# A change to a kernel

A Trainium2 kernel in raw Bass. Each change is traced through the code before it is run; then its result is given, and at the end why.

## The inputs

From the reference program:

~~~python
D_MODEL = 1024
BATCH = 1
SEQ = 512
DEPTH = 2
GRID_W = 64
CTX_LEN = 256
HEAD_DIM = 64
N_Q_HEADS = 8
N_KV_HEADS = 2
Q_GROUP = N_Q_HEADS // N_KV_HEADS
ATTN_W = N_Q_HEADS * HEAD_DIM
KV_W = N_KV_HEADS * HEAD_DIM
POOL_WINDOWS = (2, 4, 8, 16)
N_POOL_GROUPS = len(POOL_WINDOWS)
POOL_W = D_MODEL // 2
POOL_GROUP_W = POOL_W // N_POOL_GROUPS
CONV_W = D_MODEL // 2
CONV_K = 31
N_BRANCHES = 3
Q_END = ATTN_W
K_END = Q_END + KV_W
V_END = K_END + KV_W
P_END = V_END + POOL_W
C_END = P_END + 2 * CONV_W
IN_W = C_END + N_BRANCHES * D_MODEL
D_FF = -(-8 * D_MODEL // (3 * 256)) * 256
Q_BLOCK = 128
ROPE_THETA = 10000.0
EPS = 1e-6
kernel_name = 'hybrid_gqa_pool_conformer_prefix_dit'
_drawn_inputs = setup_inputs
def setup_inputs(seed: int = 0) -> dict:
    key = jax.random.key(seed)
    ks = jax.random.split(key, 32)
    f32 = jnp.float32
    D = D_MODEL
    def nrm(k, shape, scale):
        return jax.random.normal(k, shape, f32) * scale
    return {
        'x': nrm(ks[0], (BATCH, SEQ, D), 1.0),
        'c': nrm(ks[1], (BATCH, D), 1.0),
        'ctx': nrm(ks[2], (BATCH, CTX_LEN, D), 1.0),
        'c_ctx': nrm(ks[3], (D,), 1.0),
        'w_ada': nrm(ks[4], (DEPTH, D, 6 * D), 0.5 * D ** -0.5),
        'b_ada': nrm(ks[5], (DEPTH, 6 * D), 0.01),
        'g_pre1': 1.0 + nrm(ks[6], (DEPTH, D), 0.05),
        'g_post1': 1.0 + nrm(ks[7], (DEPTH, D), 0.05),
        'g_pre2': 1.0 + nrm(ks[8], (DEPTH, D), 0.05),
        'g_post2': 1.0 + nrm(ks[9], (DEPTH, D), 0.05),
        'w_in': nrm(ks[10], (DEPTH, D, IN_W), D ** -0.5),
        'q_norm': 1.0 + nrm(ks[11], (DEPTH, HEAD_DIM), 0.05),
        'k_norm': 1.0 + nrm(ks[12], (DEPTH, HEAD_DIM), 0.05),
        'w_attn_o': nrm(ks[13], (DEPTH, ATTN_W, D), ATTN_W ** -0.5),
        'pool_w': nrm(ks[14], (DEPTH, N_POOL_GROUPS, POOL_GROUP_W, POOL_GROUP_W), POOL_GROUP_W ** -0.5),
        'pool_scale': 1.0 + nrm(ks[15], (DEPTH, POOL_W), 0.05),
        'w_pool_o': nrm(ks[16], (DEPTH, POOL_W, D), POOL_W ** -0.5),
        'conv_dw': nrm(ks[17], (DEPTH, CONV_K, CONV_W), CONV_K ** -0.5),
        'conv_b': nrm(ks[18], (DEPTH, CONV_W), 0.01),
        'conv_ln_g': 1.0 + nrm(ks[19], (DEPTH, CONV_W), 0.05),
        'conv_ln_b': nrm(ks[20], (DEPTH, CONV_W), 0.01),
        'w_conv_o': nrm(ks[21], (DEPTH, CONV_W, D), CONV_W ** -0.5),
        'w_out': nrm(ks[22], (DEPTH, D, D), D ** -0.5),
        'w_ffn_in': nrm(ks[23], (DEPTH, D, 2 * D_FF), D ** -0.5),
        'w_ffn_out': nrm(ks[24], (DEPTH, D_FF, D), D_FF ** -0.5),
    }
def setup_inputs(seed=0):
    import zlib
    import numpy as np
    out = dict(_drawn_inputs(seed))
    spreads = {}
    factors = {'ctx': 4.27,
     'b_ada': 2.752,
     'g_post1': 2.727,
     'g_post2': 2.798,
     'q_norm': 8.0,
     'k_norm': 8.0,
     'pool_scale': 3.311,
     'conv_b': 8.0,
     'conv_ln_g': 4.166,
     'conv_ln_b': 28.013}
    for name, (base, spread) in spreads.items():
        noise = np.random.default_rng([zlib.crc32(name.encode()), seed]).standard_normal(out[name].shape)
        drawn = base * np.exp(spread * noise) if base else spread * noise
        out[name] = __import__('jax').numpy.asarray(drawn.astype(out[name].dtype))
    for name, factor in factors.items():
        out[name] = (out[name] * factor).astype(out[name].dtype)
    return out
~~~

## The kernel

This version passes the check below. Parts that the changes do not touch are left out, as marked.

~~~python
from contextlib import ExitStack
import numpy as np
import concourse.bass as bass
from concourse import mybir
F32 = mybir.dt.float32
F32R = mybir.dt.float32r
ACT = mybir.ActivationFunctionType
ALU = mybir.AluOpType
AX = mybir.AxisListType
P = 128
D = 1024
KT = D // P
CTX, LAT = 256, 512
T = CTX + LAT
LAYERS = 2
HD = 64
HEADS = 8
KV = 2
EPS = 1e-6
BR = 4
# ... lines 21 to 24 left out
FT = D_FF // P
GROUPS = (8, 8, 6)
# ... lines 27 to 33 stand in the diff
    FF_IN.append(_s)
# ... lines 35 to 50 stand in the diff
V_QN, V_KN, V_PS, V_DW = 80, 81, 82, 86
V_CB = V_DW + BR * TAPS
V_LG, V_LB = V_CB + BR, V_CB + 2 * BR
# ... lines 54 to 56 left out
TT = T // P
# ... lines 58 to 60 left out
GC, GL = HALF, HALF + CTX + HALF
GW = GL + LAT + HALF
CW = GW - 2 * HALF
# ... lines 64 to 73 stand in the diff
    return 8
def build(nc, io, known):
    noted = {}
    class Tally:
        def __init__(self, name):
            self.name, self.sem, self.n = name, ctx.enter_context(nc.semaphore(name)), 0
            tallies[name] = self
        def up(self, *name):
            self.n += 1
            if name:
                assert name not in noted, name
                noted[name] = (self.name, self.n)
            return self.sem, 1
        def ago(self, back=0):
            return self.sem, max(self.n - back, 1)
    tallies = {}
    def seen(*name):
        if name not in known:
            assert not known, name
            return tallies["rounded"].sem, 1
        tally, value = known[name]
        return tallies[tally].sem, value
    ctx = ExitStack()
    with ctx:
# ... lines 98 to 107 left out
        x, pt0h, pt0l, cg, cacc, ct, ml = overlay(
            "region_x", 4 * BR * (GW + CW) + 32,
            [("x", [KT, T], F32)],
            [("pt0h", [6, LAT], F32R), ("pt0l", [6, LAT], F32R)],
            [("conv_in", [BR, GW], F32), ("conv_acc", [BR, CW], F32)],
            [("conv_norm", [BR, T], F32)],
            [("merged_l", [KT, T], F32R)])
        pt1h, pt1l, acc, ada_first = overlay(
            "region_acc", 4 * KT * T,
            [("pt1h", [6, LAT], F32R), ("pt1l", [6, LAT], F32R)],
            [("acc", [KT, T], F32)],
            [("ada_first", [ADA_SLOTS, KT * P], F32)])
# ... lines 120 to 134 left out
        hh, hl, y_tmp = overlay(
            "region_h", 2 * half,
            [("h_h", [KT, T], F32R), ("h_l", [KT, T], F32R)],
            [("y_tmp", [6, T], F32)])
        gsq, xgy, gsq_sum, xgy_sum = y_tmp[:, 0:2], y_tmp[:, 2:4], y_tmp[:, 4], y_tmp[:, 5]
# ... lines 140 to 142 left out
        t1, t2, t3 = (sb(n, [800]) for n in ("t1", "t2", "t3"))
# ... lines 144 to 148 left out
        gain = sb("gain", [LAYERS, 4, KT, 2])
# ... lines 150 to 152 left out
        ps = ctx.enter_context(nc.psum_tensor("ps", [P, 8, 512], F32))
        psf = ps[:].rearrange("p b n -> p (b n)")
        A = [psf[:, 0:1024], psf[:, 1024:2048]]
        B = psf[:, 2048:3072]
        O = psf[:, 3072:3584]
        DD = psf[:, 3584:4096]
        OD, ODs = psf[:, 3072:4096], (O, DD)
# ... lines 160 to 172 left out
        x_loaded = [sem(f"x_loaded{k}") for k in range(KT)]
        rounded, split, used = Tally("rounded"), sem("split"), sem("used")
        ada_sum = Tally("ada_sum")
        ada_dot = Tally("ada_dot")
        pe_done = Tally("pe_done")
        act_tmp = Tally("act_tmp")
        act_hi = Tally("act_hi")
        act_out = Tally("act_out")
        dve_tmp = Tally("dve_tmp")
# ... lines 182 to 187 left out
        def chunks(lo):
            return ([(0, CTX, 1)] if lo == 0 else []) + [(CTX, T, 0)]
        def at(w, c0, c1):
            return w[:, 256 + c0:256 + c1]
# ... lines 192 to 227 left out
        def key_rows(ap, unit):
            h, q0, nk, q, nq, b = unit
# ... lines 230 to 236 stand in the diff
            return ns[:, (0, 1, 4, 5)[k % 4]]
        def norm_tile(n):
# ... lines 239 to 277 left out
        def _(pool):
# ... lines 279 to 289 left out
            def x_times(ly, st, lo, j):
                x_old = xm if st == "post1" else x
                if st == "post1":
                    pool.wait_ge(x_loaded[j], 16 * (ly + 2))
                pool.wait_ge(*seen("gy", ly, st, j))
                if j >= 2:
                    pool.wait_ge(*seen("vadd", ly, st, j - 2))
                out = xgy[:, j % 2, lo:T] if j else xgy_sum[:, lo:T]
                nc.gpsimd.tensor_tensor(out, x_old[:, j, lo:T], acc[:, j, lo:T], ALU.mult).then_inc(
                    *pool_norm.up("xgy", ly, st, j))
            def add_x(ly, st, lo, k):
                x_old = xm if st == "post1" else x
                if st == "post1":
                    pool.wait_ge(x_loaded[k], 16 * (ly + 2))
                pool.wait_ge(*seen("rt", ly, st, k))
                nc.gpsimd.tensor_tensor(x[:, k, lo:T], x_old[:, k, lo:T], acc[:, k, lo:T], ALU.add).then_inc(
                    *pool_norm.up("x", ly, st, k))
# ... lines 307 to 318 left out
            for ly in range(LAYERS):
                lo = lo_of(ly)
                for j in range(KT):
# ... lines 322 to 329 stand in the diff
                    for j in range(KT):
# ... lines 331 to 340 stand in the diff
                    split_run(at_s, LAYERS * SLABS)
                    for k in pool_last:
                        add_x(ly, "post2", lo, k)
        @block.tensor
        def _(pe):
            last_use = {}
            def take(w, *name):
# ... lines 348 to 354 stand in the diff
                    pe.wait_ge(split, s + 1)
# ... lines 356 to 361 stand in the diff
                                    at(out, c0, c1), w[:, s % RING, b * P:(b + 1) * P], m[:, kt, c0:c1],
                                    start=(kt == 0 and n == 0), stop=(kt == n_k - 1 and n == 2))
                        kt += 1
                    ins.then_inc(used, 1)
            def gemm_pair(outs, slabs, k_ready, cols):
                n_k, kt = sum(nb for _, _, nb in slabs), 0
# ... lines 368 to 392 left out
                    ins = nc.tensor.matmul(at(B if w == "B" else OD, c0, c1), mat, src(c0, c1), start=True, stop=True)
                ins.then_inc(*pe_done.up(*name))
            def token_sums(src, lo, kind, start=True, stop=True):
                for t in range(lo // P, TT):
                    first, last = t == lo // P, t == TT - 1
                    ins = nc.tensor.matmul(token_sum(kind, TOK[kind] + t, 1), src[:, t * P:(t + 1) * P], ones[:, 0:1],
                                           start=start and first, stop=stop and last)
                return ins
# ... lines 401 to 406 left out
            def spread(lo, kind, *name, heads=1, w="B"):
# ... lines 408 to 413 left out
                        ins = nc.tensor.matmul(at(B if w == "B" else OD, t * P, (t + 1) * P)[h * rows:(h + 1) * rows],
                                               token_rs[:, c:c + 1].to_broadcast([P, rows]), ident,
                                               start=True, stop=True)
                ins.then_inc(*pe_done.up("spread", *name))
            def square_sum(ly, st, lo, k):
                pe.wait_ge(*seen("sq2", ly, st, k))
                ins = token_sums(square(k), lo, st, start=(k == 0), stop=(k == KT - 2))
                ins.then_inc(*pe_done.up("sqsum", ly, st, k))
                noted[("stat", ly, st)] = noted[("sqsum", ly, st, k)]
# ... lines 423 to 437 stand in the diff
                shift_tile(k)
                shift_tile(k + 1)
                square_sum(0, "pre1", 0, k)
            pe.wait_ge(*seen("free", "ada", 0, 0))
            for ly in range(LAYERS):
                s0 = ly * SLABS
                lo = lo_of(ly)
                cols, full = chunks(lo), chunks(0)
# ... lines 446 to 534 left out
                for j in range(1, BR):
                    s = s0 + S_CONV + 2 * j
                    take(0, "cgate", ly, j)
                    gemm(A[0], [(s, 8)], hh, hl, cols)
# ... lines 539 to 561 stand in the diff
                    if j == 4:
                        pe.wait_ge(*seen("cqsum", ly))
# ... lines 564 to 576 stand in the diff
                    for f in range(f0, f0 + nf):
                        s = s0 + FF_IN[g] + 2 * (f - f0)
# ... lines 579 to 586 left out
                        gemm(A[1], [(s + 1, 8)], hh, hl, cols)
                    s = s0 + FF_OUT[g]
# ... lines 589 to 595 stand in the diff
        def _(act):
            nxt = [0]
# ... lines 598 to 608 left out
            def result_of(s):
                rounds(s + RING - 1)
                act.wait_ge(used, s + 1)
# ... lines 612 to 622 left out
            def h_high(ly, st, lo, shift, store=False):
                late, tile = lows_of(ly, st), norm_tile if (ly, st) == (0, "pre1") else scaled_tile
                for k in range(KT):
# ... lines 626 to 635 left out
                    if k in late:
                        act.wait_ge(*act_tmp.ago())
                        ins = nc.scalar.activation(hh[:, k, lo:T], t[:, lo:T], ACT.Copy)
                    ins.then_inc(*act_hi.up("hh", ly, st, k))
            def y_squares(ly, st, lo, j, src, scale):
                if j >= 2:
                    act.wait_ge(*seen("yadd", ly, st, j - 2))
                nc.scalar.activation((t1, t2)[j % 2][:, lo:T] if j else t3[:, lo:T], src, ACT.Square,
                                     scale=scale).then_inc(*act_tmp.up("ysq", ly, st, j))
# ... lines 645 to 651 stand in the diff
                ins.then_inc(*act_out.up("gsq", ly, st, j))
            def y_gained(ly, st, lo, j, src, which):
                if st == "post2":
# ... lines 655 to 660 stand in the diff
                ins.then_inc(*act_tmp.up("gy", ly, st, j))
            act.dma_start(cvec[:], io["c"]).then_inc(const_loaded, 16)
            act.dma_start(vec[:], io["vec"]).then_inc(const_loaded, 16)
            act.dma_start(const[:], io["const"]).then_inc(const_loaded, 16)
            for k in range(KT):
                act.dma_start(x[:, k, :], io["x"][:, k, :]).then_inc(x_loaded[k], 16)
            act.wait_ge(const_loaded, 16 * 3)
            nc.scalar.activation(silu_c[:], cvec[:], ACT.Tanh, scale=0.5).then_inc(*act_tmp.up("ctanh"))
# ... lines 669 to 672 left out
            for ly in range(LAYERS):
                s0 = ly * SLABS
# ... lines 675 to 769 left out
                def branch(b):
                    for j in range(KT):
                        s = s0 + (S_P0, S_P2)[b // 2] + 2 * j
                        result_of(s)
                        if j >= 2:
                            act.wait_ge(*seen("free", "value", ly, b, j - 2))
                        tt = (t1, t3)[j % 2]
                        nc.scalar.activation(tt[:, lo:T], at(A[0], lo, T), ACT.Tanh, scale=0.5).then_inc(
                            *act_out.up("free", "gate", ly, b, j))
                        rounds(s + RING)
                        if b == 2:
                            act.wait_ge(*seen("macc", ly, j))
                            nc.scalar.activation(mh[:, j, lo:T], acc[:, j, lo:T], ACT.Copy).then_inc(
# ... lines 783 to 790 stand in the diff
                            u0 = UC if s else UL
# ... lines 792 to 798 stand in the diff
                            u0 = UC if s else UL
                            ins = nc.scalar.activation(dh[:, c0:c1], d[:, u0:u0 + c1 - c0], ACT.Copy)
                        ins.then_inc(*act_hi.up("dh", ly, g))
                    else:
                        nc.scalar.activation(yph[:, g, lo:T], at(A[1], lo, T), ACT.Copy,
                                             scale=vec[:, ly, V_PS + g:V_PS + g + 1]).then_inc(
                            *act_hi.up("yph", ly, g))
                def ln_y():
                    act.wait_ge(*seen("taps", ly))
                    for j in range(BR):
                        for c0, c1, s in cols:
                            src = 0 if s or ly else GL - GC
# ... lines 811 to 821 left out
                def ln_act(j):
# ... lines 823 to 825 left out
                    nc.scalar.activation(ct[:, j, lo:T], ct[:, j, lo:T], ACT.Identity,
                                         scale=vec[:, ly, V_LG + j:V_LG + j + 1],
                                         bias=vec[:, ly, V_LB + j:V_LB + j + 1]).then_inc(*act_tmp.up())
                    act.wait_ge(*act_tmp.ago())
                    nc.scalar.activation(cacc[:, 2 + j % 2, lo:T], ct[:, j, lo:T], ACT.Tanh,
                                         scale=0.5).then_inc(*act_tmp.up("cth", ly, j))
                    act.wait_ge(*seen("cm", ly, j))
# ... lines 833 to 845 stand in the diff
                        ln_sq()
                    elif j == 3:
# ... lines 848 to 852 left out
                act.wait_ge(used, s0 + S_OUT)
                for k in range(KT):
                    act.dma_start(xm[:, k, lo:T], (io["x"] if ly == 0 else io["xs"])[:, k, lo:T]).then_inc(
                        x_loaded[k], 16)
                for j in range(KT):
                    result_of(s0 + S_OUT + j)
                    if j == 0:
# ... lines 860 to 868 stand in the diff
                f0 = 0
                for g, nf in enumerate(GROUPS):
# ... lines 871 to 882 left out
                    for j in range(KT):
                        result_of(s0 + FF_OUT[g] + j)
                        if g == 0:
                            nc.scalar.activation(acc[:, j, lo:T], at(A[j % 2], lo, T), ACT.Copy).then_inc(
                                *act_out.up("free", "ffo", ly, g, j))
                        elif g == 2:
                            act.wait_ge(*seen("free", "ffo", ly, g, j))
                            y_squares(ly, "post2", lo, j, acc[:, j, lo:T], 1.0)
                            if ly == 0:
                                y_gain_squares(ly, "post2", lo, j, acc[:, j, lo:T], 3)
                            y_gained(ly, "post2", lo, j, acc[:, j, lo:T], 3)
                rounds(s0 + SLABS + RING - 1)
                root("post2", TT, ly, "post2")
                if ly:
                    for k in range(KT):
                        act.wait_ge(*seen("x", ly, "post2", k))
# ... lines 899 to 901 left out
        def _(dve):
            v = nc.vector
            def link(ins, tally, *name):
                ins.then_inc(*tally.up(*name))
                dve.wait_ge(*tally.ago())
            def variance(kind, first, cols, n, *name):
                dve.wait_ge(*seen("stat", *name))
                c = TOK[kind] + first
                buf = token_rs[:, c:c + cols]
                link(v.tensor_scalar(buf, token_sum(kind, c, cols), 1.0 / n, EPS, ALU.mult, ALU.add), dve_tmp)
                link(v.reciprocal(buf, buf), dve_tmp, "var", *name)
# ... lines 913 to 934 left out
            def y_add(ly, st, lo, j):
                dve.wait_ge(*seen("ysq", ly, st, j))
                if j:
                    v.tensor_tensor(t3[:, lo:T], t3[:, lo:T], (t1, t2)[j % 2][:, lo:T], ALU.add).then_inc(
                        *dve_tmp.up("yadd", ly, st, j))
# ... lines 940 to 947 stand in the diff
                    noted[("vadd", ly, st, 0)] = noted[("xgy", ly, st, 0)]
# ... lines 949 to 963 stand in the diff
                    dve.wait_ge(*seen("gy", ly, st, KT - 1))
                v.tensor_tensor(acc[:, k, lo:T], acc[:, k, lo:T], at(B, lo, T), ALU.mult).then_inc(
# ... lines 966 to 978 stand in the diff
                dve.wait_ge(*seen("stat", *nxt))
                r = token_rs[:, TOK[st] + t0:TOK[st] + TT]
                old, new = x_sq[:, 0, t0:TT], x_sq[:, 1, t0:TT]
                link(v.tensor_tensor(new, token_sum("gsq", TOK["gsq"] + t0, n), r, ALU.mult), dve_tmp)
                link(v.scalar_tensor_tensor(out=new, in0=token_sum("xgy", TOK["xgy"] + t0, n), scalar=2.0, in1=new,
                                            op0=ALU.mult, op1=ALU.add), dve_tmp)
                link(v.tensor_tensor(new, new, r, ALU.mult), dve_tmp)
                link(v.tensor_tensor(old, old, new, ALU.add), dve_tmp)
# ... lines 987 to 1006 stand in the diff
                    for c0, c1, s in chunks(lo):
                        ins = v.scalar_tensor_tensor(
                            out=scaled_tile(k)[:, c0:c1], in0=x[:, k, c0:c1],
# ... lines 1010 to 1019 stand in the diff
            def last_residual(ly, st, lo):
                for k in range(KT):
                    post_scale(ly, st, lo, k)
                    if k not in pool_last:
                        dve.wait_ge(*dve_tmp.ago())
                        v.tensor_tensor(x[:, k, lo:T], x[:, k, lo:T], acc[:, k, lo:T], ALU.add).then_inc(
                            *dve_tmp.up("x", ly, st, k))
            def modulation(ly, g):
                m = mod[:, ly, 8 * g:8 * g + 8, :]
                b = vec[:, ly, V_BADA + 8 * g:V_BADA + 8 * g + 8]
                first = ly == 0 and g == 0
                if first:
                    dve.wait_ge(*seen("ada", 8 * g + 7))
                src = DD[:, 0:16].rearrange("p (t s) -> p t s", s=2) if first else m
# ... lines 1034 to 1056 left out
            def ada_step(*step):
                if step not in ADA_STEPS:
                    return
                for k in (ADA_STEPS[step][0], ADA_STEPS[step][0] + 1):
                    dve.wait_ge(ada_loaded[k % 2], 16 * ((k - ADA_START) // 2 + 1))
                    ada_dots(k, ada_raw[:, k % 2, :], OD)
                    if k % KT == KT - 1:
                        modulation(k // ADA, k % ADA // KT)
# ... lines 1065 to 1084 left out
            for ly in range(LAYERS):
# ... lines 1086 to 1177 left out
                for j in range(BR):
# ... lines 1179 to 1189 left out
                    dve.wait_ge(*dve_out.ago())
                    link(v.tensor_scalar(taps_of(ly, j), cg[:, j, a0:CW], vec[:, ly, V_DW + j * TAPS:V_DW + j * TAPS + 1],
                                         None, ALU.mult), dve_tap)
                    for t in range(1, FIRST):
# ... lines 1194 to 1200 stand in the diff
                                               op0=ALU.add, op1=ALU.mult).then_inc(*dve_out.up(*name))
                        return
# ... lines 1203 to 1210 left out
                for i in range(KT):
                    merge(0, i)
                    for t in range(3 - i % 2):
                        for j in range(BR):
                            dve.wait_ge(*dve_tap.ago(BR - 1))
                            shift = i // 2 * 5 + FIRST + 3 * (i % 2) + t
                            tap(j, shift, shift).then_inc(*dve_tap.up())
                dve.wait_ge(*dve_tap.ago())
                dve.wait_ge(*dve_out.ago())
                link(v.memset(t1[:, UC + CTX:UL], 0.0), dve_tmp, "taps", ly)
                if lo == 0:
# ... lines 1222 to 1228 stand in the diff
                                               scalar=vec[:, ly, V_PS + g:V_PS + g + 1], in1=yph[:, g, lo:T],
                                               op0=ALU.mult, op1=ALU.subtract).then_inc(
# ... lines 1231 to 1235 left out
                    src, e = t2, 1
                    for m in range(g):
# ... lines 1238 to 1242 left out
                        src = dst
# ... lines 1244 to 1292 left out
                for j in range(KT):
# ... lines 1294 to 1302 left out
                    elif j == 4:
                        ln_scale()
# ... lines 1305 to 1310 stand in the diff
                for j in range(KT):
# ... lines 1312 to 1318 stand in the diff
                    for f in range(f0, f0 + nf):
                        s = s0 + FF_IN[g] + 2 * (f - f0)
# ... lines 1321 to 1324 left out
                        dve.wait_ge(used, s + 2)
# ... lines 1326 to 1329 left out
                        v.tensor_tensor(midl[:, f - f0, lo:T], t3[:, lo:T], midh[:, f - f0, lo:T],
                                        ALU.subtract).then_inc(*dve_lo.up("midl", ly, f))
                        dve.wait_ge(*dve_lo.ago())
                        ada_step(ly, f"ffin{g}", f - f0)
                    f0 += nf
                    for j in range(KT):
                        if g:
                            dve.wait_ge(used, s0 + FF_OUT[g] + j + 1)
                            link(v.tensor_tensor(acc[:, j, lo:T], acc[:, j, lo:T], at(A[j % 2], lo, T), ALU.add),
                                 dve_out, "free", "ffo", ly, g, j)
                        if g < 2:
                            ada_step(ly, f"ffo{g}", j)
                        elif j:
                            y_add(ly, "post2", lo, j - 1)
# ... lines 1344 to 1352 stand in the diff
def program(nc, scratch, io):
    known = build(scratch[0], scratch[1], {})
    build(nc, io, known)
def slabs_of(l, w_in, w_attn_o, pool_w, w_pool_o, w_conv_o, w_out, w_ffn_in, w_ffn_out, out):
    q_end, v_end = HEADS * HD, HEADS * HD + 2 * KV * HD
    p_end = v_end + BR * P
    g_end = p_end + 2 * BR * P
    def put(s, w, cols, k0=0, k1=KT):
        n = k1 - k0
        out[s, :, 0:n * P] = w[k0 * P:k1 * P, cols:cols + P].reshape(n, P, P).transpose(1, 0, 2).reshape(P, n * P)
    for n, c in ((S_KV, q_end), (S_KV + 1, q_end + KV * HD)):
        put(n, w_in, c, 0, 4)
        put(n + 2, w_in, c, 4, 8)
    for j in range(BR):
# ... lines 1367 to 1381 stand in the diff
    for g, nf in enumerate(GROUPS):
        for f in range(nf):
# ... lines 1384 to 1456 left out
~~~

## The check

Each version is built for the chip and then run in the instruction-level simulator with its race detector on. The run must end, and the outputs must be finite and agree with the reference within bounds. A version can fail by a data race, a semaphore race, a deadlock, NaN or inf, wrong values, a read of memory that it has not written, or a refusal by the build. The simulator fills memory that was never written with NaN and refuses most reads of bytes that still belong to an earlier tile.

## Change 1, to the kernel above

~~~diff
--- before.py
+++ after.py
@@ -27,7 +27,7 @@
 RING = 4
 RAW = 2
 ADA = 48
-S_KV, S_Q, S_CONV, S_P0, S_POOL, S_P1, S_P2, S_OUT, S_FF = 0, 4, 8, 16, 32, 40, 56, 72, 80
+S_KV, S_Q, S_CONV, S_P0, S_POOL, S_P2, S_OUT, S_FF = 0, 4, 8, 16, 32, 56, 72, 80
 FF_IN, FF_OUT = [], []
 _s = S_FF
 for _n in GROUPS:
@@ -35,16 +35,19 @@
     FF_OUT.append(_s + 2 * _n)
     _s += 2 * _n + KT
 SLABS = _s
-POOL_ORDER = (("u", 3), ("u", 2), ("w", 3), ("u", 1), ("w", 2), ("u", 0), ("w", 1), ("w", 0))
+POOL_ORDER = (("u", 3), ("u", 2), ("w", 3), ("u", 1), ("w", 2), ("u", 0), ("w", 1), ("gate", 0), ("w", 0))
+POOL_ORDER += tuple(step for _j in range(KT - 1) for step in (("gate", _j + 1), ("value", _j))) + (("value", KT - 1),)
+S_STEP = {step: S_POOL + _n for _n, step in enumerate(POOL_ORDER)}
+POOL_BLOCKS = {"u": 8, "w": 1, "gate": 8, "value": 4}
 ADA_PE, ADA_START = KT, 2 * KT
 ADA_SLOTS = 6
 ADA_STEPS = {}
 for _phase, _slabs in (
-        ("p2", [S_P2 + 2 * _j for _j in range(KT)]), ("out", [S_OUT + _j for _j in range(4)]),
+        ("p1", {_j: S_STEP["gate", _j] for _j in (0, 3, 4, 7)}), ("p2", [S_P2 + 2 * _j for _j in range(KT)]),
         ("ffin0", [FF_IN[0] + 2 * _j for _j in range(GROUPS[0])]), ("ffo0", [FF_OUT[0] + _j for _j in range(6)]),
         ("ffin1", [FF_IN[1] + 2 * _j for _j in range(GROUPS[1])]),
         ("ffin2", [FF_IN[2] + 2 * _j for _j in range(GROUPS[2])])):
-    for _j, _slab in enumerate(_slabs):
+    for _j, _slab in (_slabs.items() if _phase == "p1" else enumerate(_slabs)):
         ADA_STEPS[(0, _phase, _j)] = (ADA_START + 2 * len(ADA_STEPS), _slab)
 assert ADA_START + 2 * len(ADA_STEPS) == LAYERS * ADA
 V_BADA, V_GPRE1, V_GPOST1, V_GPRE2, V_GPOST2 = 0, 48, 56, 64, 72
@@ -64,10 +67,10 @@
 UC, UL = 8, 8 + CTX + 8
 UW = UL + LAT + 8
 def slab_blocks(s):
-    if S_P0 <= s < S_POOL or S_P1 <= s < S_OUT:
+    if S_P0 <= s < S_POOL or S_P2 <= s < S_OUT:
         return 4 if s % 2 else 8
-    if S_POOL <= s < S_P1:
-        return 1 if POOL_ORDER[s - S_POOL][0] == "w" else 8
+    if S_POOL <= s < S_P2:
+        return POOL_BLOCKS[POOL_ORDER[s - S_POOL][0]]
     for g, n in enumerate(GROUPS):
         if FF_OUT[g] <= s < FF_OUT[g] + KT:
             return n
@@ -230,7 +233,7 @@
             n = q_tiles(unit) * P
             out = ap[:, 0:nk // P, q * n:(q + 1) * n]
             return out if n == P else out.rearrange("p k (r q) -> p k r q", q=P)
-        pool_lows, pool_lows_late, pool_last = (1, 3, 5), (5, 6, 7), (0, 2, 4, 6)
+        pool_lows, pool_lows_late, pool_last, pool_adds = (1, 3, 5), (5, 6, 7), (0, 2, 4, 6), (1, 2, 4, 5, 6)
         def lows_of(ly, st):
             return pool_lows if (ly, st) == (0, "pre1") else pool_lows_late
         def square(k):
@@ -322,8 +325,9 @@
                     stop = ly * SLABS + S_OUT + j + RING
                     split_run(at_s, stop)
                     at_s = stop
-                    x_times(ly, "post1", lo, j)
-                for k in range(0, KT, 2):
+                    if j < KT - 1:
+                        x_times(ly, "post1", lo, j)
+                for k in pool_adds:
                     add_x(ly, "post1", lo, k)
                 lows(ly, "pre2", lo)
                 if ly == 0:
@@ -331,10 +335,11 @@
                         stop = FF_OUT[2] + j + RING
                         split_run(at_s, stop)
                         at_s = stop
-                        x_times(ly, "post2", lo, j)
+                        if j < KT - 1:
+                            x_times(ly, "post2", lo, j)
                     split_run(at_s, SLABS + RING)
                     at_s = SLABS + RING
-                    for k in range(0, KT, 2):
+                    for k in pool_adds:
                         add_x(ly, "post2", lo, k)
                     lows(1, "pre1", 0)
                 else:
@@ -348,7 +353,7 @@
                 if w in last_use:
                     pe.wait_ge(*seen("free", *last_use[w]))
                 last_use[w] = name
-            def gemm(out, slabs, xh, xl, cols, k_ready=None):
+            def gemm(out, slabs, xh, xl, cols, k_ready=None, between=None):
                 kt = 0
                 n_k = sum(nb for _, nb in slabs)
                 for s, nb in slabs:
@@ -356,6 +361,8 @@
                     for b in range(nb):
                         if k_ready is not None:
                             pe.wait_ge(*k_ready(kt))
+                        if between is not None:
+                            between(kt)
                         for n, (w, m) in enumerate(((wh, xh), (wh, xl), (wl, xh))):
                             for c0, c1, _ in cols:
                                 ins = nc.tensor.matmul(
@@ -423,15 +430,26 @@
             def t_cols(t):
                 return lambda c0, c1: t[:, c0:c1]
             def renorm(ly, st, lo, nxt):
-                pe.wait_ge(*seen("ysum", ly, st))
-                token_sums(t3, lo, st).then_inc(*pe_done.up("stat", ly, st))
+                pe.wait_ge(*seen("ysq", ly, st, KT - 1))
+                token_sums(t2, lo, st, start=False).then_inc(*pe_done.up("stat", ly, st))
+                if nxt:
+                    pe.wait_ge(*seen("xgy", ly, st, KT - 1))
+                    token_sums(xgy[:, 1], lo, "xgy", start=False)
+                    pe.wait_ge(*seen("gsq", ly, st, KT - 1))
+                    token_sums(gsq[:, 1], lo, "gsq", start=False).then_inc(*pe_done.up("stat", *nxt))
                 spread(lo, st, ly, st)
                 if nxt:
-                    pe.wait_ge(*seen("usum", ly, st))
-                    token_sums(gsq_sum, lo, "gsq")
-                    pe.wait_ge(*seen("vsum", ly, st))
-                    token_sums(xgy_sum, lo, "xgy").then_inc(*pe_done.up("stat", *nxt))
                     spread(lo, nxt[1], *nxt, w="OD")
+            def early_sums(ly, st, lo, nxt, first):
+                def between(kt):
+                    if kt == first:
+                        pe.wait_ge(*seen("uadd" if nxt else "yadd", ly, st, KT - 2))
+                        token_sums(t3, lo, st, stop=False)
+                    elif kt == first + 1 and nxt:
+                        pe.wait_ge(*seen("vadd", ly, st, KT - 2))
+                        token_sums(gsq_sum, lo, "gsq", stop=False)
+                        token_sums(xgy_sum, lo, "xgy", start=False, stop=False)
+                return between
             pe.wait_ge(const_loaded, 16 * 3)
             pe.wait_ge(*seen("silu"))
             for k in range(0, KT, 2):
@@ -539,23 +557,28 @@
                     take(1, "cval", ly, j)
                     gemm(A[1], [(s + 1, 8)], hh, hl, cols)
                 def branch(b, xh, xl, j, ready=None):
-                    s = s0 + (S_P0, S_P1, S_P2)[b] + 2 * j
+                    s = s0 + (S_P0, None, S_P2)[b] + 2 * j
                     take(0, "gate", ly, b, j)
                     gemm(A[0], [(s, 8)], hh, hl, cols)
                     take(1, "value", ly, b, j)
                     gemm(A[1], [(s + 1, 4)], xh, xl, cols, None if j else ready)
+                def pool_gate(j):
+                    take(0, "gate", ly, 1, j)
+                    gemm(A[0], [(s0 + S_STEP["gate", j], 8)], hh, hl, cols)
+                def pool_product(g):
+                    take(1, "pout", ly, g)
+                    gemm(A[1], [(s0 + S_STEP["w", g], 1)], dh[:].rearrange("p (a t) -> p a t", a=1),
+                         dl[:].rearrange("p (a t) -> p a t", a=1), cols, k_ready=lambda k: seen("dl", ly, g))
                 for j in range(KT):
                     branch(0, oh, ol, j, lambda k: seen("ol", ly, k))
-                for n, (kind, g) in enumerate(POOL_ORDER):
-                    s = s0 + S_POOL + n
+                for kind, g in POOL_ORDER[:7]:
                     if kind == "u":
                         take(0, "pin", ly, g)
-                        gemm(A[0], [(s, 8)], hh, hl, cols)
+                        gemm(A[0], [(s0 + S_STEP["u", g], 8)], hh, hl, cols)
                     else:
-                        take(1, "pout", ly, g)
-                        gemm(A[1], [(s, 1)], dh[:].rearrange("p (a t) -> p a t", a=1),
-                             dl[:].rearrange("p (a t) -> p a t", a=1), cols,
-                             k_ready=lambda k: seen("dl", ly, g))
+                        pool_product(g)
+                pool_gate(0)
+                pool_product(0)
                 for j in range(KT):
                     if j == 2:
                         sums(ones, lambda c0, c1: cacc[:, 0, c0:c1], cols, ("cysum", ly), "cmu", ly)
@@ -564,13 +587,18 @@
                         token_sums(cacc[:, 0, :], lo, "conv").then_inc(*pe_done.up("stat", ly, "conv"))
                     if j == 5:
                         spread(lo, "conv", ly, "conv")
-                    branch(1, yph, ypl, j, lambda k: seen("ypl", ly, k))
+                    if j + 1 < KT:
+                        pool_gate(j + 1)
+                    take(1, "value", ly, 1, j)
+                    gemm(A[1], [(s0 + S_STEP["value", j], 4)], yph, ypl, cols,
+                         None if j else lambda k: seen("ypl", ly, k))
                 for j in range(KT):
                     branch(2, ych, ycl, j, lambda k: seen("ycl", ly, k))
                 for j in range(KT):
                     take(j % 2, "out", ly, j)
                     gemm(A[j % 2], [(s0 + S_OUT + j, 8)], mh, ml, cols,
-                         k_ready=(lambda k: seen("ml", ly, k)) if j == 0 else None)
+                         k_ready=(lambda k: seen("ml", ly, k)) if j == 0 else None,
+                         between=early_sums(ly, "post1", lo, True, 6) if j == KT - 1 else None)
                 renorm(ly, "post1", lo, (ly, "pre2"))
                 f0 = 0
                 for g, nf in enumerate(GROUPS):
@@ -589,7 +617,8 @@
                     for j in range(KT):
                         take(j % 2, "ffo", ly, g, j)
                         gemm(A[j % 2], [(s + j, nf)], midh, midl, cols,
-                             k_ready=(lambda k: seen("midl", ly, f0 + k)) if j == 0 else None)
+                             k_ready=(lambda k: seen("midl", ly, f0 + k)) if j == 0 else None,
+                             between=early_sums(ly, "post2", lo, ly == 0, 4) if g == 2 and j == KT - 1 else None)
                     f0 += nf
                 renorm(ly, "post2", lo, (1, "pre1") if ly == 0 else None)
         @block.scalar
@@ -645,7 +674,7 @@
             def y_gain_squares(ly, st, lo, j, src, which):
                 if j >= 2:
                     act.wait_ge(*seen("uadd", ly, st, j - 2))
-                out = gsq[:, j % 2] if j else gsq_sum
+                out = gsq[:, j % 2] if j else at(B, 0, T)
                 for c0, c1, s in chunks(lo):
                     ins = nc.scalar.activation(out[:, c0:c1], src[:, c0 - lo:c1 - lo], ACT.Square,
                                                scale=gain[:, ly, which, j, s:s + 1])
@@ -655,6 +684,8 @@
                     act.wait_ge(*seen("ysq", ly, st, j))
                     if ly == 0:
                         act.wait_ge(*seen("gsq", ly, st, j))
+                        if j == KT - 1:
+                            act.wait_ge(*seen("xgy", ly, st, j))
                 for c0, c1, s in chunks(lo):
                     ins = nc.scalar.activation(acc[:, j, c0:c1], src[:, c0 - lo:c1 - lo], ACT.Copy,
                                                scale=gain[:, ly, which, j, s:s + 1])
@@ -783,8 +814,19 @@
                                 *act_hi.up("mh", ly, j))
                 act.wait_ge(*seen("free", "cval", ly, BR - 1))
                 branch(0)
-                for n, (kind, g) in enumerate(POOL_ORDER):
-                    result_of(s0 + S_POOL + n)
+                def pool_tanh(j):
+                    result_of(s0 + S_STEP["gate", j])
+                    if j < 2:
+                        act.wait_ge(*seen("dl", ly, 0))
+                    else:
+                        act.wait_ge(*seen("free", "value", ly, 1, j - 2))
+                    nc.scalar.activation((t1, t3)[j % 2][:, lo:T], at(A[0], lo, T), ACT.Tanh, scale=0.5).then_inc(
+                        *act_out.up("free", "gate", ly, 1, j))
+                for kind, g in POOL_ORDER[:9]:
+                    if kind == "gate":
+                        pool_tanh(0)
+                        continue
+                    result_of(s0 + S_STEP[kind, g])
                     if kind == "u":
                         act.wait_ge(*(seen("dev", ly, g + 1) if g < BR - 1 else seen("pads", ly)))
                         for c0, c1, s in cols:
@@ -792,7 +834,7 @@
                             ins = nc.scalar.activation(t1[:, u0:u0 + c1 - c0], at(A[0], c0, c1), ACT.Copy)
                         ins.then_inc(*act_out.up("free", "pin", ly, g))
                         if g < BR - 1:
-                            act.wait_ge(used, s0 + S_POOL + POOL_ORDER.index(("w", g + 1)) + 1)
+                            act.wait_ge(used, s0 + S_STEP["w", g + 1] + 1)
                         act.wait_ge(*seen("dev", ly, g))
                         d = (t3, t2)[g % 2]
                         for c0, c1, s in cols:
@@ -833,13 +875,9 @@
                     nc.scalar.activation(ych[:, j, lo:T], ct[:, j, lo:T], ACT.Copy, scale=0.5).then_inc(
                         *act_hi.up("ych", ly, j))
                 for j in range(KT):
-                    result_of(s0 + S_P1 + 2 * j)
-                    if j >= 2:
-                        act.wait_ge(*seen("free", "value", ly, 1, j - 2))
-                    tt = (t1, t3)[j % 2]
-                    nc.scalar.activation(tt[:, lo:T], at(A[0], lo, T), ACT.Tanh, scale=0.5).then_inc(
-                        *act_out.up("free", "gate", ly, 1, j))
-                    result_of(s0 + S_P1 + 2 * j + 1)
+                    if j + 1 < KT:
+                        pool_tanh(j + 1)
+                    result_of(s0 + S_STEP["value", j])
                     if j == 0:
                         ln_y()
                     elif j == 2:
@@ -860,9 +898,13 @@
                         act.wait_ge(*seen("ml", ly, KT - 1))
                     y = at(A[j % 2], lo, T)
                     y_squares(ly, "post1", lo, j, y, 0.5)
-                    y_gained(ly, "post1", lo, j, y, 1)
+                    if j < KT - 1:
+                        y_gained(ly, "post1", lo, j, y, 1)
                     y_gain_squares(ly, "post1", lo, j, y, 1)
                     noted[("free", "out", ly, j)] = noted[("gsq", ly, "post1", j)]
+                    if j == KT - 1:
+                        y_gained(ly, "post1", lo, j, y, 1)
+                        noted[("free", "out", ly, j)] = noted[("gy", ly, "post1", j)]
                 root("post1", TT, ly, "post1")
                 root("pre2", TT, ly, "pre2")
                 h_high(ly, "pre2", lo, 3 * KT)
@@ -940,8 +982,6 @@
                     dve.wait_ge(*dve_tmp.ago())
                 else:
                     noted[("yadd", ly, st, 0)] = noted[("ysq", ly, st, 0)]
-                if j == KT - 1:
-                    noted[("ysum", ly, st)] = noted[("yadd", ly, st, j)]
             def gain_adds(ly, st, lo, j):
                 if j == 0:
                     noted[("uadd", ly, st, 0)] = noted[("gsq", ly, st, 0)]
@@ -949,15 +989,22 @@
                     return
                 dve.wait_ge(*seen("gsq", ly, st, j))
                 dve.wait_ge(*seen("gsq", ly, st, 0))
-                link(v.tensor_tensor(gsq_sum[:, lo:T], gsq_sum[:, lo:T], gsq[:, j % 2, lo:T], ALU.add), dve_tmp,
-                     "uadd", ly, st, j)
+                out = gsq_sum[:, lo:T] if j == KT - 2 else at(B, lo, T)
+                link(v.tensor_tensor(out, at(B, lo, T), gsq[:, j % 2, lo:T], ALU.add), dve_tmp, "uadd", ly, st, j)
                 dve.wait_ge(*seen("xgy", ly, st, j))
                 dve.wait_ge(*seen("xgy", ly, st, 0))
-                link(v.tensor_tensor(xgy_sum[:, lo:T], xgy_sum[:, lo:T], xgy[:, j % 2, lo:T], ALU.add), dve_tmp,
-                     "vadd", ly, st, j)
-                if j == KT - 1:
-                    noted[("usum", ly, st)] = noted[("uadd", ly, st, j)]
-                    noted[("vsum", ly, st)] = noted[("vadd", ly, st, j)]
+                old = xgy_sum[:, lo:T] if j == 1 else at(OD, lo, T)
+                out = xgy_sum[:, lo:T] if j == KT - 2 else at(OD, lo, T)
+                link(v.tensor_tensor(out, old, xgy[:, j % 2, lo:T], ALU.add), dve_tmp, "vadd", ly, st, j)
+            def last_product(ly, st, lo, src, which):
+                x_old = xm if st == "post1" else x
+                if st == "post1":
+                    dve.wait_ge(x_loaded[KT - 1], 16 * (ly + 2))
+                for c0, c1, s in chunks(lo):
+                    ins = v.scalar_tensor_tensor(out=xgy[:, 1, c0:c1], in0=src[:, c0 - lo:c1 - lo],
+                                                 scalar=gain[:, ly, which, KT - 1, s:s + 1],
+                                                 in1=x_old[:, KT - 1, c0:c1], op0=ALU.mult, op1=ALU.mult)
+                    ins.then_inc(*(dve_tmp.up() if s else dve_tmp.up("xgy", ly, st, KT - 1)))
             def post_scale(ly, st, lo, k):
                 if k == 0:
                     dve.wait_ge(*seen("spread", ly, st))
@@ -966,13 +1013,6 @@
                     *dve_tmp.up("rt", ly, st, k))
                 if k == KT - 1:
                     noted[("free", "spread", ly, st)] = noted[("rt", ly, st, k)]
-            def add_x(ly, st, lo, k):
-                dve.wait_ge(*seen("rt", ly, st, k))
-                if st == "post1":
-                    dve.wait_ge(x_loaded[k], 16 * (ly + 2))
-                x_old = xm if st == "post1" else x
-                v.tensor_tensor(x[:, k, lo:T], x_old[:, k, lo:T], acc[:, k, lo:T], ALU.add).then_inc(
-                    *dve_tmp.up("x", ly, st, k))
             def next_variance(ly, st, lo, nxt):
                 t0 = lo // P
                 n = TT - t0
@@ -987,20 +1027,15 @@
                 buf = token_rs[:, TOK[nxt[1]] + t0:TOK[nxt[1]] + TT]
                 link(v.tensor_scalar(buf, old, 1.0 / D, EPS, ALU.mult, ALU.add), dve_tmp)
                 link(v.reciprocal(buf, buf), dve_tmp, "var", *nxt)
+            def add_x(ly, st, lo, k):
+                x_old = xm if st == "post1" else x
+                if st == "post1":
+                    dve.wait_ge(x_loaded[k], 16 * (ly + 2))
+                dve.wait_ge(*dve_tmp.ago())
+                v.tensor_tensor(x[:, k, lo:T], x_old[:, k, lo:T], acc[:, k, lo:T], ALU.add).then_inc(
+                    *dve_tmp.up("x", ly, st, k))
             def renorm(ly, st, lo, nxt, which, shift):
-                y_add(ly, st, lo, KT - 1)
-                variance(st, lo // P, (T - lo) // P, D, ly, st)
-                gain_adds(ly, st, lo, KT - 1)
-                for k in range(3):
-                    post_scale(ly, st, lo, k)
-                add_x(ly, st, lo, 1)
-                dve.wait_ge(*seen("rs", ly, st))
-                next_variance(ly, st, lo, nxt)
-                for k in range(3, 5):
-                    post_scale(ly, st, lo, k)
-                add_x(ly, st, lo, 3)
-                dve.wait_ge(*seen("spread", *nxt))
-                for k in range(KT):
+                def scaled(k):
                     dve.wait_ge(*seen("x", ly, st, k))
                     if k == KT - 1:
                         dve.wait_ge(*seen("hl", *nxt, 0))
@@ -1010,10 +1045,20 @@
                             scalar=gain[:, nxt[0], which, k, s:s + 1], in1=at(OD, c0, c1),
                             op0=ALU.mult, op1=ALU.mult)
                         ins.then_inc(*(dve_tmp.up("t", *nxt, k) if s == 0 else dve_tmp.up()))
-                    if k + 5 < KT:
-                        post_scale(ly, st, lo, k + 5)
-                        if k != 1:
-                            add_x(ly, st, lo, k + 5)
+                variance(st, lo // P, (T - lo) // P, D, ly, st)
+                dve.wait_ge(*seen("rs", ly, st))
+                next_variance(ly, st, lo, nxt)
+                post_scale(ly, st, lo, 0)
+                add_x(ly, st, lo, 0)
+                for k in (1, 2):
+                    post_scale(ly, st, lo, k)
+                dve.wait_ge(*seen("spread", *nxt))
+                for k in range(KT):
+                    scaled(k)
+                    if k + 3 < KT:
+                        post_scale(ly, st, lo, k + 3)
+                        if k + 3 not in pool_adds:
+                            add_x(ly, st, lo, k + 3)
                     if k and k - 1 not in pool_lows_late:
                         low(*nxt, lo, shift, scaled_tile, k - 1)
                 noted[("free", "spread", *nxt)] = noted[("t", *nxt, KT - 1)]
@@ -1194,7 +1239,7 @@
                         link(tap(j, t, t), dve_tap)
                 def merge(b, j):
                     dve.wait_ge(*seen("free", "gate", ly, b, j))
-                    dve.wait_ge(used, s0 + (S_P0, S_P1, S_P2)[b] + 2 * j + 2)
+                    dve.wait_ge(used, s0 + (S_STEP["value", j] + 1 if b == 1 else (S_P0, None, S_P2)[b] + 2 * j + 2))
                     tt, dst, name = (t1, t3)[j % 2], acc[:, j, lo:T], ("free", "value", ly, b, j)
                     if b == 0:
                         v.scalar_tensor_tensor(out=dst, in0=tt[:, lo:T], scalar=1.0, in1=at(A[1], lo, T),
@@ -1222,7 +1267,9 @@
                     v.memset(t1[:, 0:UC], 0.0).then_inc(*dve_tmp.up())
                 link(v.memset(t1[:, UL + LAT:UW], 0.0), dve_tmp, "pads", ly)
                 b0 = 0 if lo == 0 else UL - 8
-                for n, (kind, g) in enumerate(POOL_ORDER):
+                for kind, g in POOL_ORDER[:9]:
+                    if kind == "gate":
+                        continue
                     if kind == "w":
                         dve.wait_ge(*seen("yph", ly, g))
                         v.scalar_tensor_tensor(out=ypl[:, g, lo:T], in0=at(A[1], lo, T),
@@ -1305,6 +1352,7 @@
                     elif j < 7:
                         ln_silu(2 * (j - 5))
                         ln_silu(2 * (j - 5) + 1)
+                    ada_step(ly, "p1", j)
                 for j in range(KT):
                     merge(2, j)
                     ada_step(ly, "p2", j)
@@ -1312,7 +1360,8 @@
                     if j:
                         y_add(ly, "post1", lo, j - 1)
                         gain_adds(ly, "post1", lo, j - 1)
-                    ada_step(ly, "out", j)
+                dve.wait_ge(used, s0 + S_OUT + KT)
+                last_product(ly, "post1", lo, at(A[1], lo, T), 1)
                 renorm(ly, "post1", lo, (ly, "pre2"), 2, 3 * KT)
                 f0 = 0
                 for g, nf in enumerate(GROUPS):
@@ -1344,9 +1393,9 @@
                             if ly == 0:
                                 gain_adds(ly, "post2", lo, j - 1)
                 if ly == 0:
+                    last_product(ly, "post2", lo, acc[:, KT - 1, lo:T], 3)
                     renorm(ly, "post2", lo, (1, "pre1"), 0, 0)
                 else:
-                    y_add(ly, "post2", lo, KT - 1)
                     variance("post2", lo // P, (T - lo) // P, D, ly, "post2")
                     last_residual(ly, "post2", lo)
     return noted
@@ -1367,15 +1416,16 @@
         put(S_Q + j, w_in, j * P)
         put(S_CONV + 2 * j, w_in, p_end + (BR + j) * P)
         put(S_CONV + 2 * j + 1, w_in, p_end + j * P)
-    for n, (kind, g) in enumerate(POOL_ORDER):
-        if kind == "u":
-            put(S_POOL + n, w_in, v_end + g * P)
-        else:
-            out[S_POOL + n, :, 0:P] = pool_w[g]
-    for b, (s, w) in enumerate(((S_P0, w_attn_o), (S_P1, w_pool_o), (S_P2, w_conv_o))):
-        for j in range(KT):
-            put(s + 2 * j, w_in, g_end + b * D + j * P)
-            put(s + 2 * j + 1, w, j * P, 0, BR)
+    for g in range(BR):
+        put(S_STEP["u", g], w_in, v_end + g * P)
+        out[S_STEP["w", g], :, 0:P] = pool_w[g]
+    for j in range(KT):
+        put(S_P0 + 2 * j, w_in, g_end + j * P)
+        put(S_P0 + 2 * j + 1, w_attn_o, j * P, 0, BR)
+        put(S_STEP["gate", j], w_in, g_end + D + j * P)
+        put(S_STEP["value", j], w_pool_o, j * P, 0, BR)
+        put(S_P2 + 2 * j, w_in, g_end + 2 * D + j * P)
+        put(S_P2 + 2 * j + 1, w_conv_o, j * P, 0, BR)
     for j in range(KT):
         put(S_OUT + j, w_out, j * P)
     f0 = 0
~~~

### Trace

1. Hunks in order.
 - Slab table: S_P1 is dropped, `POOL_ORDER` grows, and S_STEP, POOL_BLOCKS and the "p1" ada phase appear.
 - slab_blocks takes its block counts from the table.
 - `pool_adds` is named. Pool issues x_times only for j < 7 and add_x for (1, 2, 4, 5, 6).
 - gemm gains a `between` hook.
 - PE renorm and early_sums: the token sums are split into an early part and a last part.
 - PE pool phase: gates are issued one ahead of values. The "out" and "ffo" gemms of the last j get the hook.
 - ACT: gsq for j = 0 goes to PSUM B; the order at j = 7 changes; pool_tanh is added.
 - DVE: ysum, usum and vsum go; running sums sit in B and OD; last_product is new; renorm is reordered; merge uses S_STEP; "out" ada steps move to "p1"; the final y_add is removed.
 - Host packing follows S_STEP.

2. Slab table. The first tuple has 9 steps, then 7 pairs make 14, and one last value gives 24. S_POOL = 32 plus 24 is 56 = S_P2, so the index space closes. PE runs the first 7, gate 0, w 0, then gate j+1 and value j, which is the list's order. ACT's `POOL_ORDER[:9]` and its later loop run the same order. The ada steps are 4 + 8 + 8 + 6 + 8 + 6 = 40, and 16 + 80 = 96 = 2 * 48, which satisfies the assert.

3. Pool gates. Does pool_tanh(0) overwrite t1 while the pool window code still needs it? It waits `seen("dl", ly, 0)`, the last pool group's output on DVE. For j >= 2 it waits the merge of j-2, which read the same tt. `merge` waits `S_STEP["value", j] + 1`, the count after that slab. This closes.

4. Running sums. ACT writes gsq 0 to `at(B, 0, T)`. DVE's uadd j = 1..5 reads and writes B with one SBUF operand, and j = 6 writes `gsq_sum`. For vadd, j = 1 reads xgy_sum and writes OD, j = 2..5 stay in OD, and j = 6 writes xgy_sum. Each instruction has at most one PSUM tensor input and fp32 output, as the Trainium skill's PSUM page demands. Every name is written before it is read.

5. Accumulation bits. early_sums issues st with a start, gsq with a start, and xgy with `start=False`; the last parts use `start=False`. The PSUM page says that a start clears the bits of the whole 2 KiB bank in the quadrants written. Would gsq's start wipe the st partial? That depends on the bank that token_sum picks for each kind, and those lines are left out. The `uadd` wait before st and the `vadd` wait before gsq fit two different banks, but no verdict rests on it.

6. last_product, post1. DVE waits `used, s0 + S_OUT + KT` and reads at(A[1]), while ACT reads the same banks for y_squares(7) and y_gain_squares(7). Nothing printed orders these two reads. No bytes are altered by either, yet the same page says that reads of one bank and quadrant by two engines collide on silicon. Whether the check reports two reads is not shown. Reuse of A[1] by PE is safe against DVE's read because renorm waits `xgy, KT - 1`.

7. Does the post1 hook let PE progress? At out j = 7, kt = 6, PE waits uadd 6. DVE's loop there has only `if j: y_add(j-1); gain_adds(j-1)`, so at j = 7 it needs gsq 6 and xgy 6. Those come from ACT and Pool after gemm j = 6. The `dve.wait_ge(used, s0 + S_OUT + KT)` stands after the loop. So uadd 6 and vadd 6 arrive, and the gemm ends. This is live.

8. Does the post2 hook? PE in group g = 2, with nf = 6, issues for j = 7 `between=early_sums(ly, "post2", lo, ly == 0, 4)`. Before the matmuls of kt = 4 it executes `pe.wait_ge(*seen("uadd" if nxt else "yadd", ly, st, KT - 2))`, that is uadd 6 in layer 0. The slab's `ins.then_inc(used, 1)` comes only after all 6 blocks.
 So while PE sits there, used stands at s0 + FF_OUT[2] + 7.

9. Who makes uadd 6? The DVE loop of g = 2 reads: `if g: dve.wait_ge(used, s0 + FF_OUT[g] + j + 1)`, then the acc add, then `elif j: y_add(ly, "post2", lo, j - 1)` and `gain_adds(ly, "post2", lo, j - 1)`.
 - Trip j = 1: waits FF_OUT[2] + 2, then yadd 0 and uadd 0.
 - Trip j = 4: waits FF_OUT[2] + 5, then uadd 3.
 - Trip j = 6: waits FF_OUT[2] + 7, then uadd 5.
 - Trip j = 7: waits FF_OUT[2] + 8, and only after that yadd 6 and uadd 6.
 PE needs uadd 6 before it can raise used to FF_OUT[2] + 8, and DVE needs that value before it issues uadd 6.

10. Could another increment break the ring? `used` is raised by PE alone in the printed code, one per slab, and result_of counts it as slab + 1. Could uadd 6 be satisfied by another dve_tmp increment? seen() gives the exact recorded tally value of uadd 6, and DVE is a single stream stopped at its wait, so dve_tmp cannot reach it. Nothing issues gain_adds(6) elsewhere; the renorm calls for KT - 1 were removed and never covered 6. In layer 1 the same ring exists with yadd 6. The cycle holds on every schedule.

11. Remaining places. In DVE renorm, x is produced by DVE for 0, 3, 7 and by Pool for 1, 2, 4, 5, 6, so each `seen("x")` has a source. scaled(k) follows post_scale of k by up to three steps, so Pool's `rt` waits are met. In post2 y_gained(7) waits xgy 7 before scaling acc in place, which closes that write after read. The host packing uses the same S_STEP indices.

12. Weighing. The ring between PE's mid-gemm wait and DVE's `used` wait at layer 0, group 2, j = 7 is certain and unconditional. The two-reader overlap on A[1] comes earlier in the program but depends on timing and on whether two reads count. Forecast: the run stops in the first layer's final FFN output gemm, with PE and DVE waiting on each other.

Verdict before the run: it deadlocks (chance of passing: 3 in 100).

### Result

The version failed with a data race.

~~~text
PsumBankConflict: PSUM bank conflict (core 0): DVE READ(ps) and the earlier Activation READ(ps) both use PSUM bank 2, partitions 0-31, and nothing orders them: the earlier instruction is Activation instruction #392 and engine DVE is only synchronized with Activation instructions through #390.
Prior Instruction I-14611 : ACT Activation wait:S[dve_tmp]>=300 out=[dt.float32@t2_set:[[800, 128], [1, 768]]] in=[dt.float32@ps_set+1280:[[4096, 128], [1, 768]], 0, 0.5, 0] func=ActivationFunctionType.Square  update:S[act_tmp]++1
Current Instruction I-17619 : DVE TensorScalarPtr wait:S[x_loaded7]>=32 out=[dt.float32@y_tmp_set+2304:[[4608, 128], [1, 256]]] in=[dt.float32@ps_set+1280:[[4096, 128], [1, 256]], dt.float32@gain_set+31:[[128, 128], [1, 1]], dt.float32@x_again_set+5376:[[6144, 128], [1, 256]]] op0=AluOpType.mult reverse0=False op1=AluOpType.mult reverse1=False apply_transpose=False is_tensor_scalar_addr=False is_scalar_tensor_tensor=True is_tensor_tensor_scan=False negate_second_output=False  update:S[dve_tmp]++1
~~~

## Why change 1 failed

Another version passed the same check. Against the failing version (the hunks that bear on the fault; 4 others are left out):

~~~diff
--- before.py
+++ after.py
@@ -996,15 +986,13 @@
                 old = xgy_sum[:, lo:T] if j == 1 else at(OD, lo, T)
                 out = xgy_sum[:, lo:T] if j == KT - 2 else at(OD, lo, T)
                 link(v.tensor_tensor(out, old, xgy[:, j % 2, lo:T], ALU.add), dve_tmp, "vadd", ly, st, j)
-            def last_product(ly, st, lo, src, which):
+            def last_product(ly, st, lo):
                 x_old = xm if st == "post1" else x
                 if st == "post1":
                     dve.wait_ge(x_loaded[KT - 1], 16 * (ly + 2))
-                for c0, c1, s in chunks(lo):
-                    ins = v.scalar_tensor_tensor(out=xgy[:, 1, c0:c1], in0=src[:, c0 - lo:c1 - lo],
-                                                 scalar=gain[:, ly, which, KT - 1, s:s + 1],
-                                                 in1=x_old[:, KT - 1, c0:c1], op0=ALU.mult, op1=ALU.mult)
-                    ins.then_inc(*(dve_tmp.up() if s else dve_tmp.up("xgy", ly, st, KT - 1)))
+                dve.wait_ge(*seen("gy", ly, st, KT - 1))
+                v.tensor_tensor(xgy[:, 1, lo:T], x_old[:, KT - 1, lo:T], acc[:, KT - 1, lo:T], ALU.mult).then_inc(
+                    *dve_tmp.up("xgy", ly, st, KT - 1))
             def post_scale(ly, st, lo, k):
                 if k == 0:
                     dve.wait_ge(*seen("spread", ly, st))
@@ -1360,8 +1348,7 @@
                     if j:
                         y_add(ly, "post1", lo, j - 1)
                         gain_adds(ly, "post1", lo, j - 1)
-                dve.wait_ge(used, s0 + S_OUT + KT)
-                last_product(ly, "post1", lo, at(A[1], lo, T), 1)
+                last_product(ly, "post1", lo)
                 renorm(ly, "post1", lo, (ly, "pre2"), 2, 3 * KT)
                 f0 = 0
                 for g, nf in enumerate(GROUPS):
@@ -1382,18 +1369,18 @@
                         ada_step(ly, f"ffin{g}", f - f0)
                     f0 += nf
                     for j in range(KT):
+                        if g == 2 and j:
+                            y_add(ly, "post2", lo, j - 1)
+                            if ly == 0:
+                                gain_adds(ly, "post2", lo, j - 1)
                         if g:
                             dve.wait_ge(used, s0 + FF_OUT[g] + j + 1)
                             link(v.tensor_tensor(acc[:, j, lo:T], acc[:, j, lo:T], at(A[j % 2], lo, T), ALU.add),
                                  dve_out, "free", "ffo", ly, g, j)
                         if g < 2:
                             ada_step(ly, f"ffo{g}", j)
-                        elif j:
-                            y_add(ly, "post2", lo, j - 1)
-                            if ly == 0:
-                                gain_adds(ly, "post2", lo, j - 1)
                 if ly == 0:
-                    last_product(ly, "post2", lo, acc[:, KT - 1, lo:T], 3)
+                    last_product(ly, "post2", lo)
                     renorm(ly, "post2", lo, (1, "pre1"), 0, 0)
                 else:
                     variance("post2", lo // P, (T - lo) // P, D, ly, "post2")
~~~

The fault is the new `last_product` call in "post1". DVE waits only `used, s0 + S_OUT + KT` and `x_loaded[KT - 1]`, then reads `at(A[1], lo, T)`. ACT reads the same PSUM in `y_squares(ly, "post1", lo, j, y, 0.5)` for j = 7, released by that same `used` count.

In layer 0, A[1] starts at 1024 and `at` adds 256, which gives the message's `ps_set+1280`. DVE's first chunk covers 1280 to 1535, all in bank 2. `gain_set+31` is (8 + 7) * 2 + 1, and `x_loaded7>=32` is 16 * (0 + 2). The prior instruction, with scale 0.5 into t2, is `y_squares` of j = 7.

`used` orders DVE after PE. The latest ACT work that DVE's printed waits before this cover is gsq 6, which precedes #392.

The deciding rule is in the message and on the PSUM page: two engines on one bank and quadrant must be ordered, two reads included.

The repair drops the PSUM read. `last_product` waits `seen("gy", ly, st, KT - 1)` and multiplies `acc`, which is in SBUF, and the `used` wait goes with the old call. This is a cure. A chip would be harmed when the reads overlap: that page measured ScalarE and VectorE reads raising `PSUM_COLLISION` and returning wrong data. No chip run was made of this kernel.

The trace in hindsight. Step 6 found the exact pair and wrote "Nothing printed orders these two reads", then dropped it with "Whether the check reports two reads is not shown". The page the step cited includes reads against reads.

Step 12 then ranked it low because it "depends on timing". The missing order is fixed by the code: the detector asks for a wait, and none of the waits before the read covers ACT's j = 7. This place also comes before the final FFN gemm of layer 0.

The ring in steps 8 to 10 stands on the printed lines of the failing version: PE waits `uadd` 6 before raising `used` to FF_OUT[2] + 8, and DVE waited for that value first. It was not run, since the race stopped the run earlier. The passing version lacks it, because `y_add` and `gain_adds` for j - 1 now stand ahead of the `used` wait.

To carry over. When a change makes a second engine read a PSUM tile, look for a wait that orders it against the other engine's reads of that bank, since a wait on the matmul does not order it against the other engine's reads of that matmul's result. Rank such an unordered pair by where it stands in the program, not by how likely the overlap seems.
